# A change to a kernel

A Trainium2 kernel in raw Bass. Each change is traced through the code before it is run; then its result is given, and at the end why.

## The inputs

From the reference program:

~~~python
D_MODEL = 2048
BATCH = 1
SEQ = 256
DEPTH = 1
DEC_BATCH = 8
DEC_SEQ = 8
PAST_LEN = 2048
PAGE_SIZE = 128
N_META = 16
MIX_WIDTH = D_MODEL
GLA_WIDTH = MIX_WIDTH // 2
GLA_HEADS = 4
GLA_DV = GLA_WIDTH // GLA_HEADS
GLA_DK = GLA_DV // 2
GLA_KEY_WIDTH = GLA_HEADS * GLA_DK
GLA_RANK = 16
GLA_GATE_NORM = 16.0
GLA_CHUNK = 64
S5_WIDTH = MIX_WIDTH - GLA_WIDTH
S5_GROUP = 16
S5_GROUPS = S5_WIDTH // S5_GROUP
S5_STATE = 64
N_GROUPS = 4
EXPERTS_PER_GROUP = 8
N_EXPERTS = N_GROUPS * EXPERTS_PER_GROUP
EXPERT_HIDDEN = D_MODEL // 4
TOP_K = 2
EXPERT_BLOCK = 128
EPS = 1e-6
IN_COLS = 2 * GLA_KEY_WIDTH + 2 * GLA_WIDTH + GLA_RANK + S5_WIDTH
kernel_name = 'hymba_gla_s5_hmoe_step'
~~~

The reference program's inputs, by name, type and shape:

~~~text
x_prompt: float32 [1, 256, 2048]
x_sample: float32 [8, 8, 2048]
state_gla: float32 [1, 8, 4, 128, 256]
state_s5_re: float32 [1, 8, 64, 64]
state_s5_im: float32 [1, 8, 64, 64]
meta: float32 [16, 2048]
g_mix: float32 [1, 2048]
w_in: float32 [1, 2048, 4112]
w_gk2: float32 [1, 16, 512]
b_gk: float32 [1, 512]
g_gla: float32 [1, 4, 256]
lam_re: float32 [1, 64, 64]
lam_im: float32 [1, 64, 64]
log_dt: float32 [1, 64]
s5_b_re: float32 [1, 64, 64, 16]
s5_b_im: float32 [1, 64, 64, 16]
s5_c_re: float32 [1, 64, 16, 64]
s5_c_im: float32 [1, 64, 16, 64]
d_skip: float32 [1, 64, 16]
w_glu: float32 [1, 1024, 1024]
b_glu: float32 [1, 1024]
w_out: float32 [1, 2048, 2048]
g_ffn: float32 [1, 2048]
w_rg: float32 [1, 2048, 4]
b_rg: float32 [1, 4]
w_re: float32 [1, 4, 2048, 8]
b_re: float32 [1, 4, 8]
w_gate: float32 [1, 32, 2048, 512]
w_up: float32 [1, 32, 2048, 512]
w_down: float32 [1, 32, 512, 2048]
g_final: float32 [2048]
~~~

## The kernel

This version passes the check below. Parts that the changes do not touch are left out, as marked.

~~~python
import math
from contextlib import ExitStack
import concourse.bass as bass
from concourse import mybir
F32 = mybir.dt.float32
I32 = mybir.dt.int32
U32 = mybir.dt.uint32
BF16 = mybir.dt.bfloat16
ALU = mybir.AluOpType
ACT = mybir.ActivationFunctionType
AX = mybir.AxisListType
D = 2048
KT = D // 128
N_META, SEQ, NSEQ, DSEQ = 16, 256, 8, 8
NPRE = N_META + SEQ
NS = NSEQ * DSEQ
# ... lines 17 to 22 stand in the diff
NJ = G * P // 128
LC = 4
NCK, NPC, NCO, MC = T // LC, NPRE // LC, TO // LC, N_META // LC
NB = NJ // 4
CL = 32
NCP = (NPRE + CL - 1) // CL
PADT = NCP * CL - NPRE
NCS = NS // CL
NCH = NCP + NCS
SPC = CL // DSEQ
NG, EPG, NE, HID = 4, 8, 32, 512
CAP = 32
EPR = 4
SLOTS = EPR * CAP
# ... lines 37 to 42 left out
EPS = 1e-6
# ... lines 44 to 54 left out
TIDX = {t: i for i, t in enumerate(TILES)}
CHUNKS = ([("u", i) for i in range(4)] + [("q", i) for i in range(2)] + [("k", i) for i in range(2)]
          + [("v", i) for i in range(4)] + [("r", i) for i in range(4)] + [("glu", i) for i in range(4)]
          + [("out", i) for i in range(8)])
CIDX = {c: i for i, c in enumerate(CHUNKS)}
# ... lines 60 to 66 stand in the diff
S5_OUT = [h + 6 for h in S5_TURN]
class Steps:
    def __init__(self, eng, sem):
        self.eng, self.sem, self.n = eng, sem, 0
# ... lines 71 to 73 left out
    def sync(self):
        if self.n:
            self.eng.wait_ge(self.sem, self.n)
class Region:
    def __init__(self, arena, start, size):
        self.arena, self.at, self.end = arena, start, start + size
# ... lines 80 to 88 left out
def bc(ap, axis, n):
    shape = list(ap.shape)
    assert shape[axis] == 1
    shape[axis] = n
    return ap.broadcast_to(shape)
def build(nc, A):
    ctx = ExitStack()
    with ctx:
        def sem(name):
            return ctx.enter_context(nc.semaphore(name))
        arena = ctx.enter_context(nc.sbuf_tensor("arena", [128, ARENA], F32))
        ps = ctx.enter_context(nc.psum_tensor("ps", [128, 8, 512], F32))
# ... lines 101 to 108 left out
        BW = [r.take(2, 4, 128) for _ in range(2)]
        CA = [r.take(2, 4, 128) for _ in range(2)]
        AK, AKr = r.take(2, LC, NJ), r.take(2, LC - 1, NJ)
        dR, MAG4 = r.take(NJ), r.take(NJ)
        ra.take(16 * T)
        at_xn = ra.at
        xnT = ra.take(KT, T)
        at_u = ra.at
        U4 = ra.take(NB, 4, NCK)
        qT = ra.take(NCH, H, CL)
        kT = ra.take(NCH, H, CL)
# ... lines 120 to 125 left out
        wgk = ra.take(H * DK)
        ra.take(KT * RANK)
        gmask32 = ra.take(384)
        glu_t = [Region(arena, ra.at - 384, 384).take(TO), Region(arena, at_g - T, T).take(TO)]
        xr = arena[0:XT_ROWS, at_v:at_v + 3 * D].rearrange("p (t d) -> p t d", t=3)
        r = Region(arena, at_g, NCH * H * CL)
        h0 = r.take(2, NSEQ, NJ)
# ... lines 133 to 174 left out
        lam_ld = r.take(2, 128, parts=NJ)
        st_ld = r.take(4, 128)
        b_ld = r.take(2, NJ * GC)
        prm = r.take(21, NJ)
# ... lines 179 to 181 left out
        Gm = [r.take(4, 128) for _ in range(2)]
# ... lines 183 to 185 left out
        vec_ld = r.take(128, parts=20)
        d_ld = r.take(LC, 32, parts=NJ)
        ldt_ld = r.take(2, parts=NJ)
        ldt_x = r.take(2, P, parts=NJ)
# ... lines 190 to 195 left out
        S = r.take(H, DV)
        BP = r.take(2, NJ, 32)
# ... lines 198 to 200 left out
        cmaskS = r.take(128)
        qmask = r.take(SPC, CL)
        s5mask = r.take(NCK)
        gmask8 = r.take(256)
        wa = r.take(KT, 32)
# ... lines 206 to 214 left out
        ident = r.take(128)
        cmaskP = r.take(128)
        hmask = r.take(H)
        hsmask = r.take(H * SPC)
        gmix = r.take(KT)
# ... lines 220 to 222 left out
        vecs = arena[:, at_vec:at_vec + 20]
        smask = r.take(SPC)
# ... lines 225 to 265 left out
        logT = Region(arena, at_b + D, 2 * TO).take(2, TO, parts=NL)
        ovcmp = r.take(EPR * NOP, NE)
        ovf = r.take(EPR * NOP)
        hjunk = Region(arena, at_d + 6144 + 1024, 256).take(256)
# ... lines 270 to 277 stand in the diff
        s5_loaded = sem("s5_loaded")
        ldt_loaded = sem("ldt_loaded")
        c_loaded = sem("c_loaded")
        masks_made = sem("masks_made")
        ident_made = sem("ident_made")
        pool_steps, act_steps, dve_steps = sem("pool_steps"), sem("act_steps"), sem("dve_steps")
        xn_scaled = [sem(f"xn_scaled{t}") for t in range(3)]
        lam_loaded = sem("lam_loaded")
        vec_loaded = sem("vec_loaded")
        ldt_spread = sem("ldt_spread")
        vec_ready = sem("vec_ready")
        xn_turned = sem("xn_turned")
        xn_ready = sem("xn_ready")
        prm_turned = sem("prm_turned")
        prm_ready = sem("prm_ready")
        h0_ready = sem("h0_ready")
        dt_ready = sem("dt_ready")
        arg_ready = sem("arg_ready")
        trig_ready = sem("trig_ready")
# ... lines 297 to 390 left out
        XB = (2, 3, 5, 6)
        OB = ((0, 1, 4), (5, 6, 7))
        FB = (5, 7)
        TR = [128, 128, 64]
        BU = (2, 3)
        (LR, LI, LDT, DT, X, TH, N_, R_, T1, T2, CARG, MAG, SI, CO, ABR, ABI, DEN, RDEN, FR, FI) = range(20)
        def pr(i):
            return prm[:, i, :]
        par = prm[:, 20, 8:10]
# ... lines 400 to 412 left out
        def _(sp):
# ... lines 414 to 416 left out
            xp, xs = A["x_prompt"][0], A["x_sample"].rearrange("b t d -> (b t) d")
            def load_chunk(n):
                kind, i = CHUNKS[n]
                if n >= 2:
                    k0, i0 = CHUNKS[n - 2]
                    if k0 == "out":
                        sp.wait_ge(wout_done, 3 * (i0 + 1))
                    else:
                        sp.wait_ge(proj_done, TIDX[(k0, 2 * i0 + 1)] + 1)
                if kind == "glu":
                    src, dst = w_glu[:, :, 256 * i:256 * i + 256], ring[n % 2][:, 0:2048]
                elif kind == "out":
                    src, dst = w_out[:, :, 256 * i:256 * i + 256], ring[n % 2]
                else:
# ... lines 431 to 456 stand in the diff
            sp.dma_start(wa[:, :, 0:RANK], w_in[:, :, OFF_A:OFF_A + RANK]).then_inc(small_loaded, 16)
            for n in range(2, CIDX[("out", 2)]):
                load_chunk(n)
                if n == CIDX[("r", 3)]:
                    sp.wait_ge(h_used, NB)
                    for s_ in range(SPC):
                        sp.dma_start(sstate[0][:, s_], A["state_gla"][0, s_].rearrange("h k v -> k h v"))\
                          .then_inc(ss_loaded[0], 16)
                if n == CIDX[("glu", 2)]:
                    sp.wait_ge(proj_done, TIDX[("glu", 0)])
                    for s_ in range(SPC):
                        sp.dma_start(sstate[1][:, s_], A["state_gla"][0, SPC + s_].rearrange("h k v -> k h v"))\
                          .then_inc(ss_loaded[1], 16)
            def expert_weights(e, first, pieces, fine=False):
                step = 1 if fine else 2
                for j in pieces[::step]:
                    if j < 8:
                        name, at = ("w_gate", "w_up")[j // 2 % 2], 2 * (j // 4) + j % 2
                        src, used = A[name][0].rearrange("e (p k) n -> e p (k n)", k=KT), 4 * (j // 4) + 2 * (j % 2) + 2
                    else:
                        src, at, used = A["w_down"][0].rearrange("e (p k) n -> e p (k n)", k=4), j - 8, j + 1
                    if not fine:
                        used += 2 if j < 8 else 1
                    if first is not None:
                        sp.wait_ge(weights_used, 12 * first + (used - 12))
# ... lines 482 to 484 left out
            sp.wait_ge(st_added, 2 * st_count(NCH))
            sp.dma_start(A["new_gla_prompt"][0, 0].rearrange("h k v -> k h v"), S).then_inc(s_stored, 16)
# ... lines 487 to 489 left out
            for i in range(2, 8):
                load_chunk(CIDX[("out", i)])
                if i == 2:
                    sp.wait_ge(mix_gla, 2 * (NCH - 1))
                    sp.wait_ge(states_stored, 32)
# ... lines 495 to 498 left out
            sp.wait_ge(small_done, 1)
# ... lines 500 to 510 left out
            for t in range(3):
                sp.wait_ge(fin_ready, t + 1)
                sp.dma_start(outs[t], hn[0:TR[t], t, :]).then_inc(y_stored, 16)
            sp.wait_ge(y_scattered, 32)
        @block.gpsimd
        def _(pool):
            gp = nc.gpsimd
            st = Steps(pool, pool_steps)
            def keep(ap, pattern, base, mult, count=masks_made):
                st.sync()
                return gp.affine_select(out=ap, in_=ap, compare_op=ALU.is_ge, fill=0.0, base=base,
                                        pattern=pattern, channel_multiplier=mult)
            st(gp.memset(ident, 1.0))
# ... lines 524 to 571 stand in the diff
                st(gp.tensor_tensor(o, a, b, ALU.add))
            def sub(o, a, b):
                st(gp.tensor_tensor(o, a, b, ALU.subtract))
            pool.wait_ge(prm_ready, 1)
            pool.wait_ge(dt_ready, 1)
            mul(pr(X), pr(LR), pr(DT))
            mul(pr(TH), pr(LI), pr(DT))
            mul(pr(T1), pr(LR), pr(LR))
            mul(pr(T2), pr(LI), pr(LI))
            st.sync()
            gp.tensor_tensor(pr(DEN), pr(T1), pr(T2), ALU.add).then_inc(arg_ready, 1)
# ... lines 583 to 591 left out
            st(gp.tensor_scalar(pr(T1), pr(N_), TWO_PI_3, None, ALU.mult))
            sub(pr(R_), pr(R_), pr(T2))
            st.sync()
            sub(pr(R_), pr(R_), pr(T1))
            st.sync()
            st(gp.tensor_scalar(pr(R_), pr(R_), 3.1415925, -3.1415925, ALU.min, ALU.max))
            st.sync()
            st(gp.tensor_scalar(pr(T1), pr(R_), 0.0, None, ALU.min))
            st(gp.tensor_scalar(pr(T2), pr(R_), 0.0, None, ALU.max))
            st.sync()
# ... lines 602 to 607 stand in the diff
            mul(ab_im, pr(MAG), pr(SI))
            st.sync()
            st(gp.tensor_scalar(pr(N_), ab_re, -1.0, None, ALU.add))
            mul(pr(T2), ab_im, pr(LI))
            mul(pr(FI), ab_im, pr(LR))
            st.sync()
            mul(pr(T1), pr(N_), pr(LR))
            mul(pr(FR), pr(N_), pr(LI))
            st.sync()
            sub(pr(FI), pr(FI), pr(FR))
            add(pr(T1), pr(T1), pr(T2))
            st.sync()
            pool.wait_ge(dt_ready, 2)
# ... lines 621 to 640 stand in the diff
                er, ei = (bc(x.unsqueeze(2), 2, w) for x in e)
                st.sync()
                mul(t[0], a[0], er)
                mul(t[1], a[1], ei)
                mul(t[2], a[0], ei)
                mul(t[3], a[1], er)
# ... lines 647 to 661 left out
            pool.wait_ge(h0_ready, 1)
# ... lines 663 to 683 left out
            pool.sem_inc(tables_ready, 1)
            pool.wait_ge(xn_turned, 12)
# ... lines 686 to 688 left out
            pool.sem_inc(masks_made, 1)
# ... lines 690 to 692 left out
            for r_, name in enumerate(("re", "im")):
                pool.dma_start(A[f"new_s5_{name}_prompt"].rearrange("l b (j g) p -> (l b j) (g p)", g=2),
                               hlT[0:NJ, 3 * r_, :]).then_inc(stores, 16)
                dst = A[f"new_s5_{name}_sample"].rearrange("l b (j g) p -> (l b j) (g p)", g=2)
# ... lines 697 to 753 left out
            pool.sem_inc(rconst, 1)
# ... lines 755 to 757 left out
            pool.dma_start(gfin, A["g_final"].rearrange("(a d) -> a d", a=1).broadcast_to([128, D])).then_inc(gfin_loaded, 16)
# ... lines 759 to 782 left out
            pool.indirect_dma_start(out=A["y_prompt"].rearrange("b t (x d) -> (b t x) d", x=4),
                                    out_offset=bass.IndirectOffsetOnAxis(ap=row_p, axis=0), in_=yq, in_offset=None,
                                    bounds_check=4 * SEQ - 1, oob_is_err=False).then_inc(y_scattered, 16)
            pool.indirect_dma_start(out=A["y_sample"].rearrange("b t (x d) -> (b t x) d", x=4),
                                    out_offset=bass.IndirectOffsetOnAxis(ap=row_s, axis=0), in_=yq, in_offset=None,
                                    bounds_check=4 * NS - 1, oob_is_err=False).then_inc(y_scattered, 16)
        @block.scalar
# ... lines 790 to 836 stand in the diff
                    out = CT[:, i // 2, 4 * (i % 2):4 * (i % 2) + 4, :].rearrange("p c x -> p (c x)")
                    sc.activation(out, ps[:, CB[i], :], ACT.Copy).then_inc(ct_ready, 1)
            def copy_weights(c):
# ... lines 840 to 842 left out
                for r_ in range(2):
                    sc.activation(BW[c % 2][:, r_].rearrange("p q s -> p (q s)"), ps[:, WB[r_], :], ACT.Copy)\
                      .then_inc(bt_ready, 1)
            def decay(c):
                if c == 0:
                    act.wait_ge(trig_ready, 4)
                    act.wait_ge(masks_made, 1)
                if c >= 2:
                    act.wait_ge(scanned, 2 * (c - 1))
                for q in range(4):
                    j = 4 * c + q
                    sc.activation(dec[c % 2][:, q], s5mask, ACT.Copy, scale=MAG4[:, j:j + 1]).then_inc(dec_ready, 1)
            def keep_last(c):
                act.wait_ge(rotated, 2 * (c + 1))
                act.wait_ge(h0_ready, 1)
# ... lines 858 to 862 left out
                for r_ in range(2):
                    sc.activation(hp[:, r_, :, NPC:NCK:DSEQ // LC],
                                  h0[:, r_, :, 4 * c:4 * c + 4].rearrange("p s q -> p q s"), ACT.Copy).then_inc(hl_saved, 1)
# ... lines 866 to 872 left out
            def evacuate(p):
                kind, i = TILES[p]
                act.wait_ge(proj_done, p + 1)
                src = ps[:, p % 2, 0:T]
# ... lines 877 to 881 left out
                elif kind == "a":
                    act.wait_ge(xn_turned, 12)
                    sc.activation(aT, src, ACT.Copy).then_inc(proj_read, 1)
                elif kind in "qkv":
                    if kind == "v" and i == 0:
                        act.wait_ge(xn_turned, 12)
                    if kind == "v":
                        h_, dst = i // 2, vT[:, i % 2].rearrange("p c (h i) -> p c h i", i=CL)
                    else:
                        h_, dst = i, qT if kind == "q" else kT
                    scale = DK ** -0.5 if kind == "q" else 1.0
                    st(sc.activation(dst[:, 0, h_, PADT:CL], src[:, 0:N_META], ACT.Copy, scale=scale))
                    sc.activation(dst[:, 1:, h_, :], src[:, N_META:].rearrange("p (c i) -> p c i", i=CL), ACT.Copy,
                                  scale=scale).then_inc(proj_read, 1)
                elif kind == "gk":
                    act.wait_ge(scanned, 2 * NB)
                    act.wait_ge(hl_saved, 2 * NB)
                    act.wait_ge(vec_ready, 2)
# ... lines 900 to 902 left out
                elif kind == "r":
                    sc.activation(rT[:, i, :], src[:, 0:TO], ACT.Silu).then_inc(proj_read, 1)
                else:
                    if i >= 2:
                        act.wait_ge(mix_s5, i - 1)
                    sc.activation(glu_t[i % 2], src[:, 0:TO], ACT.Sigmoid, bias=bglu[:, i:i + 1]).then_inc(proj_read, 1)
            def gates():
# ... lines 910 to 915 left out
                sc.activation(flat[2], flat[2], ACT.Exp, scale=-1.0).then_inc(gate_abs, 1)
# ... lines 917 to 919 left out
                sc.activation(flat[1], flat[0], ACT.Exp, scale=1.0 / 16).then_inc(gate_exp, 1)
                sc.activation(flat[2], flat[2], ACT.Exp, scale=-1.0 / 16).then_inc(gate_exp, 1)
                act.wait_ge(gate_b, 5)
                sc.activation(flat[0], flat[0], ACT.Exp, scale=1.0 / 16).then_inc(gate_exp, 1)
            def copy_v(c):
# ... lines 925 to 927 left out
                sc.activation(Vn[c % 2], ps[:, 4, 0:DV], ACT.Copy).then_inc(v_copied, 1)
            def read_o(c):
                if c >= 1:
                    act.wait_ge(o_done, c)
                    st(sc.activation(junk, ps[:, 6, 0:DV], ACT.Square, accum_out=gss[:, c - 1:c]))
                    sc.activation(o_all[:, c - 1, :], ps[:, 6, 0:DV], ACT.Copy).then_inc(o_read, 1)
            def scale_o(chunks):
# ... lines 935 to 940 stand in the diff
                    for c in range(NB):
                        if S5_TURN[c] == h_:
                            copy_weights(c)
# ... lines 944 to 958 left out
                if TILES[p] == ("glu", 5):
                    act.wait_ge(o_sqrt, 1)
                    sc.activation(gss[:, 0:NCH - 1], gss[:, 0:NCH - 1], ACT.Sqrt).then_inc(o_sqrt, 1)
# ... lines 962 to 969 left out
            for i in range(2):
                act.wait_ge(hl_turned, i + 1)
                sc.activation(hlT[:, 3 * i:3 * i + 3, :], ps[:, 2 + i, 0:384].rearrange("p (a b) -> p a b", b=128),
                              ACT.Copy).then_inc(hl_copied, 1)
            load_table(ACT.Sqrt)
            for i in range(8):
                for t in range(3):
# ... lines 977 to 979 left out
                    sc.activation(hjunk[0:TR[t]], hrow[0:TR[t], t, 256 * i:256 * i + 256], ACT.Square,
                                  accum_out=ssp[0:TR[t], t, i:i + 1]).then_inc(h_ss, 1)
            act.wait_ge(h_rstd, 1)
            sc.activation(ssum[:, 0:3], ssum[:, 0:3], ACT.Sqrt).then_inc(h_rstd, 1)
            for n in range(12):
                t, g_ = n // 4, n % 4
                act.wait_ge(hn_turned, n + 1)
                sc.activation(hnT[:, 4 * g_:4 * g_ + 4, 128 * t:128 * t + TR[t]],
                              ps[:, XB[n % 4], 0:4 * TR[t]].rearrange("p (k t) -> p k t", k=4), ACT.Copy).then_inc(hnT_ready, 1)
# ... lines 989 to 995 left out
            def expert(m, i, inputs, last=False):
# ... lines 997 to 1008 left out
                for x in range(2):
                    sc.activation(Os[CAP * i:CAP * i + CAP, 512 * x:512 * x + 512],
                                  ps[CAP * x:CAP * x + CAP, 6 + i % 2, :], ACT.Copy).then_inc(out_a, 1)
# ... lines 1012 to 1035 left out
            def token_root(t):
# ... lines 1037 to 1040 left out
                sc.activation(ssum[0:TR[t], 8 + t:9 + t], ssum[0:TR[t], 8 + t:9 + t], ACT.Sqrt).then_inc(fin_rstd[t], 1)
# ... lines 1042 to 1048 left out
            load_table(ACT.Silu)
            act.wait_ge(hsel_done, 1)
            sc.activation(hsel, ps[:, 6, :], ACT.Copy).then_inc(hsel_copied, 1)
            expert(m_last, 3, None, True)
            load_table(ACT.Sqrt)
            act.wait_ge(yq_ready, 1)
            act.wait_ge(sc_done, 6 * m_last + 6)
            sc.activation(Os[:, 0:512], yq, ACT.Square, accum_out=ssq[:, 0:1]).then_inc(yq_ss, 1)
            act.wait_ge(yq_root, 1)
            sc.activation(ssq[:, 1:2], ssq[:, 1:2], ACT.Sqrt).then_inc(yq_root, 1)
        @block.vector
# ... lines 1060 to 1091 stand in the diff
                for g2 in range(2):
                    st(ve.tensor_scalar(pv[:, :, g2, :], c_ld[:, r_], par[:, g2:g2 + 1], 1.0 if r_ == 0 else -1.0,
                                        ALU.mult, ALU.mult))
            st.sync()
            dve.sem_inc(pad_ready, 1)
            def powers_b(c):
                js = slice(4 * c, 4 * c + 4)
                a = [bc(AKr[:, r_, :, js].rearrange("p k q -> p q k").unsqueeze(3), 3, 32) for r_ in range(2)]
                b = [bc(BP[:, r_, js, :].unsqueeze(2), 2, LC - 1) for r_ in range(2)]
                o = [pad4[:, r_, :, 0:LC - 1, :] for r_ in range(2)]
# ... lines 1102 to 1114 left out
                dve.sem_inc(pad_ready, 1)
# ... lines 1116 to 1278 left out
            def add_states(c):
                sample = c >= NCP
                for s_ in range(SPC if sample else 1):
                    dve.wait_ge(st_done, st_count(c) + (4 * (s_ // 2) + 3 + s_ % 2 if sample else 2))
                    for h_ in range(H):
                        b_, at = state_bank(c, s_, h_)
                        if sample:
                            dst = sstate[c - NCP][:, s_, h_]
                            dcol = eb[:, c, h_, DSEQ * s_ + DSEQ - 1:DSEQ * s_ + DSEQ]
                        else:
                            dst, dcol = S[:, h_], eb[:, c, h_, CL - 1:CL]
# ... lines 1290 to 1316 left out
            for c in range(NCH - 1):
                for hf in range(2):
                    n = 2 * c + hf
                    dve.wait_ge(o_turned, n + 1)
                    dst = mixT[:, hf:8:2, CL * c:CL * c + CL]
# ... lines 1322 to 1324 left out
            for i in range(8):
                for t in range(3):
                    dve.wait_ge(wout_done, 3 * i + t + 1)
                    if t < 2:
                        d_ = hrow[:, t, 256 * i:256 * i + 256]
                        ve.tensor_tensor(d_, d_, ps[:, OB[i % 2][t], 0:256], ALU.add).then_inc(h_added, 1)
                    else:
                        d_ = hrow[0:NS, t, 256 * i:256 * i + 128]
                        st(ve.tensor_tensor(d_, d_, ps[0:NS, OB[i % 2][t], 0:128], ALU.add))
                        d_ = hrow[0:NS, t, 256 * i + 128:256 * i + 256]
# ... lines 1335 to 1452 left out
            def to_diagonals():
                for t in range(3):
                    for k in range(4):
                        src = (destf, ewt)[k // 2][0:TR[t], t, k % 2:k % 2 + 1]
# ... lines 1457 to 1478 left out
            def add_part(m, i, last=False):
# ... lines 1480 to 1482 left out
                d_ = hrow[0:TR[t], t, 1024 * j:1024 * j + 1024]
# ... lines 1484 to 1616 left out
            ve.tensor_scalar(ssq[:, 1:2], ps[:, 1, 2:3], 1.0 / D, EPS, ALU.mult, ALU.add).then_inc(yq_root, 1)
            dve.wait_ge(yq_root, 2)
            ve.reciprocal(ssq[:, 2:3], ssq[:, 1:2]).then_inc(yq_root, 1)
# ... lines 1620 to 1625 left out
        def _(pe):
            te = nc.tensor
            pe.wait_ge(ident_made, 1)
            pe.wait_ge(lam_loaded, 32)
# ... lines 1630 to 1639 stand in the diff
                if n >= 4:
                    pe.wait_ge(xn_ready, n - 3)
                for k in range(4):
# ... lines 1643 to 1654 stand in the diff
                    for x in range(4):
                        mm = te.transpose(ps[:, CB[i], 128 * x:128 * x + 128], pad[:, i // 2, 4 * (i % 2) + x, :], ident)
                    mm.then_inc(pad_turned, 1)
            def s5_turn(c):
                pe.wait_ge(pad_ready, c + 2)
                if c == 0:
                    pe.wait_ge(ct_ready, 4)
                    pe.wait_ge(h0_ready, 1)
                    pe.wait_ge(vec_ready, 2)
# ... lines 1664 to 1674 left out
            def s5_in(c):
# ... lines 1676 to 1678 left out
                te.transpose(ps[:, YB[c % 2], TO:TO + 128], KT_, ident).then_inc(pad_turned, 1)
# ... lines 1680 to 1719 left out
            def gla_back(c):
# ... lines 1721 to 1727 left out
                if sample:
                    pe.wait_ge(ss_loaded[c - NCP], 16 * SPC)
                if not sample:
                    states(c, 0, (0, 1)).then_inc(st_done, 1)
                if c:
                    te.matmul(ps[:, 6, 0:DV], PTm[c % 2], Vn[c % 2], start=True, stop=False, skip_group_check=True)
                    for s_ in range(SPC if sample else 1):
                        for h_ in range(H):
                            rows = slice(CL * h_, CL * h_ + CL)
# ... lines 1737 to 1746 left out
            def states(c, s_, heads):
                for h_ in heads:
                    rows = slice(CL * h_, CL * h_ + CL)
# ... lines 1750 to 1752 left out
            def sample_states(c, s_):
# ... lines 1754 to 1756 left out
                states(c, s_, (0, 1)).then_inc(st_done, 1)
                states(c, s_ + 1, (0, 1)).then_inc(st_done, 1)
                pe.wait_ge(st_done, n + 1)
                states(c, s_, (2, 3)).then_inc(st_done, 1)
                pe.wait_ge(st_done, n + 2)
                states(c, s_ + 1, (2, 3)).then_inc(st_done, 1)
            def gla_half(h_):
                for c in range(NCH):
                    if c >= NCP and GLA_BACK[c] + 1 == h_:
                        sample_states(c, 2)
                    if GLA_BACK[c] == h_:
                        gla_back(c)
# ... lines 1769 to 1774 stand in the diff
                if p >= 2:
                    pe.wait_ge(proj_read, p - 1)
                n = CIDX[(kind, i // 2)] if kind in ("u", "q", "k", "v", "r", "glu") else None
# ... lines 1778 to 1814 left out
            for c in range(NCH - 1):
                pe.wait_ge(o_scaled, c + 1)
                for hf in range(2):
# ... lines 1818 to 1820 left out
                    te.transpose(ps[:, XB[n % 4], 0:128], o_all[:, c, 128 * hf:128 * hf + 128], ident).then_inc(o_turned, 1)
# ... lines 1822 to 1908 left out
            def add_back(m, i, last=False):
                t, j = i // 2, i % 2
                b_ = 2 if last and i % 2 else 4
                rows = slice(0, SLOTS - CAP if last else SLOTS)
# ... lines 1913 to 2064 left out
~~~

## The check

Each version is built for the chip and then run in the instruction-level simulator with its race detector on. The run must end, and the outputs must be finite and agree with the reference within bounds. A version can fail by a data race, a semaphore race, a deadlock, NaN or inf, wrong values, a read of memory that it has not written, or a refusal by the build. The simulator fills memory that was never written with NaN and refuses most reads of bytes that still belong to an earlier tile.

## Change 1, to the kernel above

~~~diff
--- before.py
+++ after.py
@@ -17,6 +17,7 @@
 T = NPRE + NS
 TO = SEQ + NS
 XT_ROWS = T // 3
+XW = 256
 H, DK, DV = 4, 128, 256
 RANK = 16
 G, P, GC = 64, 64, 16
@@ -60,7 +61,7 @@
 COL0 = {"u": OFF_U, "q": OFF_Q, "k": OFF_K, "v": OFF_V, "r": OFF_R}
 GLA_FRONT = [2 * TIDX[("r", 5)] + c for c in range(6)] + [2 * TIDX[("glu", c)] for c in range(5)]
 GLA_BACK = [f + 1 for f in GLA_FRONT]
-C_TILE = 2
+STATE_TILE, C_TILE = 1, 2
 S5_TURN = [12 + 5 * c for c in range(NB)]
 S5_IN = [h + 2 for h in S5_TURN]
 S5_KEEP = [h + 4 for h in S5_TURN]
@@ -270,8 +271,8 @@
         xss = Region(arena, at_g + 1024, 16).take(2, 3)
         x_loaded = [sem(f"x_loaded{t}") for t in range(3)]
         ring_loaded = [sem("ring_loaded0"), sem("ring_loaded1")]
-        xn_sq, xn_mean = sem("xn_sq"), sem("xn_mean")
-        xn_sqrt, xn_rstd = sem("xn_sqrt"), sem("xn_rstd")
+        xn_sq, xn_sqrt, xn_rstd = sem("xn_sq"), sem("xn_sqrt"), sem("xn_rstd")
+        xn_ready_act = sem("xn_ready_act")
         s_stored, states_stored = sem("s_stored"), sem("states_stored")
         gmix_loaded = sem("gmix_loaded")
         small_loaded = sem("small_loaded")
@@ -431,26 +432,32 @@
                     c0 = COL0[kind] + 256 * i
                     src, dst = w_in[:, :, c0:c0 + 256], ring[n % 2]
                 sp.dma_start(dst.rearrange("p (k n) -> p k n", n=256), src).then_inc(ring_loaded[n % 2], 16)
-            sp.dma_start(ldt_ld, A["log_dt"][0].rearrange("(j g) -> j g", g=2)).then_inc(ldt_loaded, 16)
-            for r_, name in enumerate(("lam_re", "lam_im")):
-                sp.dma_start(lam_ld[:, r_, :], A[name][0].rearrange("(j g) p -> j (g p)", g=2)).then_inc(lam_loaded, 16)
-            sp.dma_start(xr[0:N_META, 0, :], A["meta"]).then_inc(x_loaded[0], 16)
-            sp.dma_start(xr[N_META:XT_ROWS, 0, :], xp[0:96, :]).then_inc(x_loaded[0], 16)
-            sp.dma_start(xr[:, 1, :], xp[96:208, :]).then_inc(x_loaded[1], 16)
-            sp.dma_start(xr[0:48, 2, :], xp[208:256, :]).then_inc(x_loaded[2], 16)
-            sp.dma_start(xr[48:112, 2, :], xs).then_inc(x_loaded[2], 16)
+            def load_rows(dst, src, t):
+                for b in range(2):
+                    d_, s_ = (v.rearrange("r (a b w) -> b r a w", b=2, w=XW)[b] for v in (dst, src))
+                    sp.dma_start(d_, s_).then_inc(x_loaded[t], 16)
+            load_rows(xr[0:N_META, 0, :], A["meta"], 0)
+            load_rows(xr[N_META:XT_ROWS, 0, :], xp[0:96, :], 0)
+            load_rows(xr[:, 1, :], xp[96:208, :], 1)
+            load_rows(xr[0:48, 2, :], xp[208:256, :], 2)
+            load_rows(xr[48:112, 2, :], xs, 2)
             load_chunk(0)
+            for r_, name in enumerate(("s5_b_re", "s5_b_im")):
+                src = A[name][0].rearrange("(j g) p c -> (g p) j c", g=2)
+                sp.dma_start(b_ld[:, r_, :].rearrange("p (j c) -> p j c", c=GC), src).then_inc(s5_loaded, 16)
+            sp.dma_start(vec_ld[0:8], A["g_gla"][0].rearrange("h (m p) -> (h m) p", p=128)).then_inc(vec_loaded, 16)
+            sp.dma_start(d_ld, bc(A["d_skip"][0].rearrange("(j g) x -> j (g x)", g=2).unsqueeze(1), 1, LC))\
+                .then_inc(vec_loaded, 16)
+            sp.dma_start(vec_ld[8:12], A["b_gk"][0].rearrange("(h p) -> h p", p=128)).then_inc(vec_loaded, 16)
+            sp.dma_start(vec_ld[12:20], A["b_glu"][0].rearrange("(c p) -> c p", p=128)).then_inc(vec_loaded, 16)
             for r_, name in enumerate(("state_s5_re", "state_s5_im")):
                 src = A[name][0].rearrange("b (j g) p -> (b j) (g p)", g=2)
                 for m in range(2):
-                    sp.dma_start(st_ld[:, 2 * r_ + m, :], src[128 * m:128 * m + 128, :]).then_inc(s5_loaded, 16)
-            for r_, name in enumerate(("s5_b_re", "s5_b_im")):
-                src = A[name][0].rearrange("(j g) p c -> (g p) j c", g=2)
-                sp.dma_start(b_ld[:, r_, :].rearrange("p (j c) -> p j c", c=GC), src).then_inc(s5_loaded, 16)
-            load_chunk(1)
+                    sp.dma_start(st_ld[:, 2 * r_ + m, :], src[128 * m:128 * m + 128, :]).then_inc(c_loaded, 16)
             for r_, name in enumerate(("s5_c_re", "s5_c_im")):
                 src = A[name][0].rearrange("(c g) x p -> (g x) c p", g=8)
                 sp.dma_start(c_ld[:, r_], src).then_inc(c_loaded, 16)
+            load_chunk(1)
             sp.wait_ge(masks_made, 1)
             for x in range(4):
                 sp.dma_start(wgk[32 * x:32 * x + RANK], A["w_gk2"][0]).then_inc(small_loaded, 16)
@@ -524,48 +531,6 @@
             st(keep(ident, [[-1, 128]], 0, 1))
             st.sync()
             keep(ident, [[1, 128]], 0, -1).then_inc(ident_made, 1)
-            for m, w in ((cmaskP, CL), (cmaskS, DSEQ)):
-                st(gp.memset(m, 1.0))
-                st(keep(m, [[1, 128]], 0, -1))
-                st(keep(m, [[-w, 128 // w], [0, w]], 0, 1))
-            for m, w in ((hmask, CL), (hsmask, DSEQ)):
-                st(gp.memset(m, 1.0))
-                st(keep(m, [[-w, 128 // w]], 0, 1))
-                st(keep(m, [[w, 128 // w]], w - 1, -1))
-            st.sync()
-            st(gp.tensor_tensor(hsmask[:, 0:2 * SPC], hsmask[:, 0:2 * SPC], hsmask[:, 2 * SPC:], ALU.add))
-            st.sync()
-            st(gp.tensor_tensor(smask, hsmask[:, 0:SPC], hsmask[:, SPC:2 * SPC], ALU.add))
-            st(gp.memset(qmask, 1.0))
-            st(keep(qmask, [[-DSEQ, SPC], [1, CL]], 0, 0))
-            st(keep(qmask, [[DSEQ, SPC], [-1, CL]], DSEQ - 1, 0))
-            st(gp.memset(s5mask, 1.0))
-            st(gp.memset(gmask32, 1.0))
-            st(gp.memset(gmask8, 1.0))
-            st.sync()
-            st(gp.memset(s5mask[:, 0:1], 0.0))
-            st(gp.memset(s5mask[:, NPC:NCK:DSEQ // LC], 0.0))
-            st(gp.memset(gmask32[:, 0:384:CL], 0.0))
-            st(gp.memset(gmask8[:, 0:256:DSEQ], 0.0))
-            m8 = prm[:, 20, 0:8]
-            st(gp.memset(m8, 1.0))
-            st(keep(m8, [[-GC, 8]], 0, 1))
-            st(keep(m8, [[GC, 8]], GC - 1, -1))
-            st.sync()
-            p4 = prm[:, 20, 10:14]
-            m8v = m8.rearrange("p (a g) -> p a g", g=2)
-            st(gp.tensor_tensor(p4.rearrange("p (a g) -> p a g", g=2), m8v[:, 0:2], m8v[:, 2:4], ALU.add))
-            st.sync()
-            st(gp.tensor_tensor(par, p4[:, 0:2], p4[:, 2:4], ALU.add))
-            for m in (qT, kT):
-                st(gp.memset(m[:, 0, :, 0:PADT], 0.0))
-            st(gp.memset(BP, 0.0))
-            st(gp.memset(wgk, 0.0))
-            st(gp.memset(wa[:, :, RANK:], 0.0))
-            for b in range(2):
-                st(gp.memset(Gm[b], 0.0))
-            st.sync()
-            pool.sem_inc(masks_made, 1)
             def mul(o, a, b):
                 st(gp.tensor_tensor(o, a, b, ALU.mult))
             def add(o, a, b):
@@ -602,6 +567,48 @@
             sub(pr(T2), pr(T2), pr(T1))
             st.sync()
             gp.tensor_scalar(pr(CARG), pr(T2), -1.0, math.pi / 2, ALU.mult, ALU.add).then_inc(arg_ready, 1)
+            for m, w in ((cmaskP, CL), (cmaskS, DSEQ)):
+                st(gp.memset(m, 1.0))
+                st(keep(m, [[1, 128]], 0, -1))
+                st(keep(m, [[-w, 128 // w], [0, w]], 0, 1))
+            for m, w in ((hmask, CL), (hsmask, DSEQ)):
+                st(gp.memset(m, 1.0))
+                st(keep(m, [[-w, 128 // w]], 0, 1))
+                st(keep(m, [[w, 128 // w]], w - 1, -1))
+            st.sync()
+            st(gp.tensor_tensor(hsmask[:, 0:2 * SPC], hsmask[:, 0:2 * SPC], hsmask[:, 2 * SPC:], ALU.add))
+            st.sync()
+            st(gp.tensor_tensor(smask, hsmask[:, 0:SPC], hsmask[:, SPC:2 * SPC], ALU.add))
+            st(gp.memset(qmask, 1.0))
+            st(keep(qmask, [[-DSEQ, SPC], [1, CL]], 0, 0))
+            st(keep(qmask, [[DSEQ, SPC], [-1, CL]], DSEQ - 1, 0))
+            st(gp.memset(s5mask, 1.0))
+            st(gp.memset(gmask32, 1.0))
+            st(gp.memset(gmask8, 1.0))
+            st.sync()
+            st(gp.memset(s5mask[:, 0:1], 0.0))
+            st(gp.memset(s5mask[:, NPC:NCK:DSEQ // LC], 0.0))
+            st(gp.memset(gmask32[:, 0:384:CL], 0.0))
+            st(gp.memset(gmask8[:, 0:256:DSEQ], 0.0))
+            m8 = prm[:, 20, 0:8]
+            st(gp.memset(m8, 1.0))
+            st(keep(m8, [[-GC, 8]], 0, 1))
+            st(keep(m8, [[GC, 8]], GC - 1, -1))
+            st.sync()
+            p4 = prm[:, 20, 10:14]
+            m8v = m8.rearrange("p (a g) -> p a g", g=2)
+            st(gp.tensor_tensor(p4.rearrange("p (a g) -> p a g", g=2), m8v[:, 0:2], m8v[:, 2:4], ALU.add))
+            st.sync()
+            st(gp.tensor_tensor(par, p4[:, 0:2], p4[:, 2:4], ALU.add))
+            for m in (qT, kT):
+                st(gp.memset(m[:, 0, :, 0:PADT], 0.0))
+            st(gp.memset(BP, 0.0))
+            st(gp.memset(wgk, 0.0))
+            st(gp.memset(wa[:, :, RANK:], 0.0))
+            for b in range(2):
+                st(gp.memset(Gm[b], 0.0))
+            st.sync()
+            pool.sem_inc(masks_made, 1)
             pool.wait_ge(trig_ready, 4)
             ab_re, ab_im = AK[:, 0, 0], AK[:, 1, 0]
             mul(ab_re, pr(MAG), pr(CO))
@@ -621,20 +628,9 @@
             mul(pr(FI), pr(FI), pr(RDEN))
             mul(pr(FR), pr(T1), pr(RDEN))
             st.sync()
-            pool.wait_ge(s5_loaded, 16 * 6)
+            pool.sem_inc(trig_ready, 1)
             tb = Region(arena, at_d + 1344 + 16, 1456)
             ta, tc = tb.take(NJ, GC), tb.take(NJ, GC)
-            bv = [b_ld[:, r_, :].rearrange("p (j c) -> p j c", c=GC) for r_ in range(2)]
-            fr, fi = (bc(pr(x).unsqueeze(2), 2, GC) for x in (FR, FI))
-            for r_ in range(2):
-                st.sync()
-                mul(ta, fr, bv[r_])
-                mul(tc, fi, bv[1 - r_])
-                st.sync()
-                padv = BP[:, r_].rearrange("p j (g x) -> p j g x", g=2)
-                for g2 in range(2):
-                    rows = slice(64 * g2, 64 * g2 + 64)
-                    st(gp.tensor_tensor(padv[rows, :, g2, :], ta[rows], tc[rows], ALU.subtract if r_ == 0 else ALU.add))
             tw = [x.rearrange("p j c -> p (j c)")[:, 256 * i:256 * i + 256] for x in (ta, tc) for i in range(2)]
             def cmul(o, a, e, w):
                 t = [x[:, 0:NJ * w].rearrange("p (j w) -> p j w", w=w) for x in tw]
@@ -790,47 +786,58 @@
         def _(act):
             sc = nc.scalar
             st = Steps(act, act_steps)
+            act.dma_start(ldt_ld, A["log_dt"][0].rearrange("(j g) -> j g", g=2)).then_inc(ldt_loaded, 16)
+            for r_, name in enumerate(("lam_re", "lam_im")):
+                act.dma_start(lam_ld[:, r_, :], A[name][0].rearrange("(j g) p -> j (g p)", g=2)).then_inc(lam_loaded, 16)
             act.dma_start(gmix, A["g_mix"][0].rearrange("(p k) -> p k", k=KT)).then_inc(gmix_loaded, 16)
-            act.dma_start(vec_ld[0:8], A["g_gla"][0].rearrange("h (m p) -> (h m) p", p=128)).then_inc(vec_loaded, 16)
-            act.dma_start(d_ld, bc(A["d_skip"][0].rearrange("(j g) x -> j (g x)", g=2).unsqueeze(1), 1, LC))\
-                .then_inc(vec_loaded, 16)
-            act.dma_start(vec_ld[8:12], A["b_gk"][0].rearrange("(h p) -> h p", p=128)).then_inc(vec_loaded, 16)
-            act.dma_start(vec_ld[12:20], A["b_glu"][0].rearrange("(c p) -> c p", p=128)).then_inc(vec_loaded, 16)
             act.wait_ge(ident_made, 1)
             def load_table(func):
                 st.sync()
                 st(sc.activation(warm, ident[0:1, 0:1], func))
-            load_table(ACT.Sqrt)
-            def square(t):
-                act.wait_ge(x_loaded[t], (32, 16, 32)[t])
-                ejunk = arena[0:XT_ROWS, D * t:D * t + D]
-                sc.activation(ejunk, xr[:, t, :], ACT.Square, accum_out=xss[0:XT_ROWS, 0, t:t + 1]).then_inc(xn_sq, 1)
-            def root(t):
-                act.wait_ge(xn_mean, t + 1)
-                sc.activation(xss[0:XT_ROWS, 0, t:t + 1], xss[0:XT_ROWS, 0, t:t + 1], ACT.Sqrt).then_inc(xn_sqrt, 1)
-            square(0)
-            root(0)
-            square(1)
-            root(1)
-            square(2)
-            root(2)
-            act.wait_ge(xn_rstd, 2)
-            sc.activation(xr[:, 1, :], xr[:, 1, :], ACT.Copy, scale=xss[0:XT_ROWS, 1, 1:2]).then_inc(xn_scaled[1], 1)
+            load_table(ACT.Exp)
             act.wait_ge(prm_turned, 1)
             sc.activation(prm[:, LR:LDT + 1, :], ps[:, 4, 0:3 * NJ].rearrange("p (a j) -> p a j", a=3), ACT.Copy)\
               .then_inc(prm_ready, 1)
-            sc.activation(dR, ps[:, 4, 4 * NJ:5 * NJ], ACT.Copy).then_inc(vec_ready, 1)
-            sc.activation(vecs, ps[:, 4, 3 * NJ:3 * NJ + 20], ACT.Copy).then_inc(vec_ready, 1)
             act.wait_ge(prm_ready, 1)
             sc.activation(pr(DT), pr(LDT), ACT.Exp).then_inc(dt_ready, 1)
-            act.wait_ge(prm_turned, 2)
-            act.wait_ge(xn_turned, 12)
-            sc.activation(h0.rearrange("p r b j -> p (r b j)"), ps[:, 7, :], ACT.Copy).then_inc(h0_ready, 1)
+            load_table(ACT.Sqrt)
+            def square(t):
+                act.wait_ge(x_loaded[t], (64, 32, 64)[t])
+                if t == 2:
+                    act.wait_ge(xn_sq, 1)
+                ejunk = arena[0:XT_ROWS, D * (t % 2):D * (t % 2) + D]
+                sc.activation(ejunk, xr[:, t, :], ACT.Square, accum_out=xss[0:XT_ROWS, 0, t:t + 1]).then_inc(xn_sq, 1)
+            def root(t):
+                act.wait_ge(xn_rstd, 2 * t + 1)
+                sc.activation(xss[0:XT_ROWS, 0, t:t + 1], xss[0:XT_ROWS, 0, t:t + 1], ACT.Sqrt).then_inc(xn_sqrt, 1)
+            def part(n):
+                t, g = n // 4, n % 4
+                act.wait_ge(gmix_loaded, 16)
+                act.wait_ge(xn_turned, n + 1)
+                for k in range(4):
+                    x = sc.activation(xnT[:, 4 * g + k, XT_ROWS * t:XT_ROWS * t + XT_ROWS],
+                                      ps[:, XB[n % 4], XT_ROWS * k:XT_ROWS * k + XT_ROWS], ACT.Copy,
+                                      scale=gmix[:, 4 * g + k:4 * g + k + 1])
+                x.then_inc(xn_ready_act, 1)
+            for t in range(3):
+                square(t)
+                root(t)
+            act.wait_ge(xn_rstd, 6)
+            sc.activation(xr[:, 2, :], xr[:, 2, :], ACT.Copy, scale=xss[0:XT_ROWS, 1, 2:3]).then_inc(xn_scaled[2], 1)
+            load_table(ACT.Exp)
             act.wait_ge(arg_ready, 2)
             sc.activation(pr(MAG), pr(X), ACT.Exp).then_inc(trig_ready, 1)
             sc.activation(MAG4, pr(X), ACT.Exp, scale=float(LC)).then_inc(trig_ready, 1)
+            part(9)
+            part(11)
             sc.activation(pr(SI), pr(R_), ACT.Sin).then_inc(trig_ready, 1)
             sc.activation(pr(CO), pr(CARG), ACT.Sin).then_inc(trig_ready, 1)
+            def copy_states():
+                act.wait_ge(prm_turned, 2)
+                sc.activation(dR, ps[:, 4, 4 * NJ:5 * NJ], ACT.Copy).then_inc(vec_ready, 1)
+                sc.activation(vecs, ps[:, 4, 3 * NJ:3 * NJ + 20], ACT.Copy).then_inc(vec_ready, 1)
+                act.wait_ge(xn_turned, 12)
+                sc.activation(h0.rearrange("p r b j -> p (r b j)"), ps[:, 7, :], ACT.Copy).then_inc(h0_ready, 1)
             def copy_c():
                 for i in range(4):
                     act.wait_ge(pad_turned, i + 1)
@@ -935,6 +942,8 @@
                 for c in chunks:
                     sc.activation(o_all[:, c, :], o_all[:, c, :], ACT.Copy, scale=gss[:, 16 + c:17 + c]).then_inc(o_scaled, 1)
             for p in range(len(TILES)):
+                if p == STATE_TILE:
+                    copy_states()
                 if p == C_TILE:
                     copy_c()
                 for h_ in (2 * p, 2 * p + 1):
@@ -1060,32 +1069,53 @@
         def _(dve):
             ve = nc.vector
             st = Steps(dve, dve_steps)
-            def root_inverse(t):
+            def mean(t):
                 v = xss[0:XT_ROWS, 0, t:t + 1]
                 dve.wait_ge(xn_sq, t + 1)
-                ve.tensor_scalar(v, v, 1.0 / D, EPS, ALU.mult, ALU.add).then_inc(xn_mean, 1)
+                ve.tensor_scalar(v, v, 1.0 / D, EPS, ALU.mult, ALU.add).then_inc(xn_rstd, 1)
+            def inverse(t):
                 dve.wait_ge(xn_sqrt, t + 1)
-                ve.reciprocal(xss[0:XT_ROWS, 1, t:t + 1], v).then_inc(xn_rstd, 1)
+                ve.reciprocal(xss[0:XT_ROWS, 1, t:t + 1], xss[0:XT_ROWS, 0, t:t + 1]).then_inc(xn_rstd, 1)
             def scale(t):
-                dve.wait_ge(xn_rstd, t + 1)
+                dve.wait_ge(xn_rstd, 2 * t + 2)
                 ve.tensor_scalar(xr[:, t, :], xr[:, t, :], xss[0:XT_ROWS, 1, t:t + 1], None, ALU.mult).then_inc(xn_scaled[t], 1)
-            dve.wait_ge(ldt_loaded, 16)
-            ve.tensor_copy(ldt_x, bc(ldt_ld.unsqueeze(2), 2, P)).then_inc(ldt_spread, 1)
-            root_inverse(0)
-            scale(0)
-            root_inverse(1)
-            root_inverse(2)
-            scale(2)
-            dve.wait_ge(gmix_loaded, 16)
-            for n in range(12):
+            def part(n):
                 t, g = n // 4, n % 4
                 dve.wait_ge(xn_turned, n + 1)
                 ve.tensor_tensor(xnT[:, 4 * g:4 * g + 4, XT_ROWS * t:XT_ROWS * t + XT_ROWS],
                                  ps[:, XB[n % 4], 0:4 * XT_ROWS].rearrange("p (k t) -> p k t", k=4),
                                  bc(gmix[:, 4 * g:4 * g + 4].unsqueeze(2), 2, XT_ROWS), ALU.mult).then_inc(xn_ready, 1)
+            dve.wait_ge(ldt_loaded, 16)
+            ve.tensor_copy(ldt_x, bc(ldt_ld.unsqueeze(2), 2, P)).then_inc(ldt_spread, 1)
+            for t in range(2):
+                mean(t)
+                inverse(t)
+                scale(t)
+            dve.wait_ge(gmix_loaded, 16)
+            part(0)
+            mean(2)
+            part(1)
+            inverse(2)
+            for n in (2, 3, 4, 5, 6, 7, 8, 10):
+                part(n)
             dve.wait_ge(arg_ready, 1)
             ve.reciprocal(pr(RDEN), pr(DEN)).then_inc(dt_ready, 1)
-            dve.wait_ge(c_loaded, 32)
+            dve.wait_ge(trig_ready, 5)
+            dve.wait_ge(s5_loaded, 16 * 2)
+            dve.wait_ge(masks_made, 1)
+            ta, tc = (x.rearrange("p r q s -> p (r q s)")[:, 0:NJ * GC].rearrange("p (j c) -> p j c", c=GC) for x in BW)
+            bv = [b_ld[:, r_, :].rearrange("p (j c) -> p j c", c=GC) for r_ in range(2)]
+            fr, fi = (bc(pr(x).unsqueeze(2), 2, GC) for x in (FR, FI))
+            for r_ in range(2):
+                st.sync()
+                st(ve.tensor_tensor(ta, fr, bv[r_], ALU.mult))
+                st(ve.tensor_tensor(tc, fi, bv[1 - r_], ALU.mult))
+                st.sync()
+                padv = BP[:, r_].rearrange("p j (g x) -> p j g x", g=2)
+                for g2 in range(2):
+                    half = slice(64 * g2, 64 * g2 + 64)
+                    st(ve.tensor_tensor(padv[half, :, g2, :], ta[half], tc[half], ALU.subtract if r_ == 0 else ALU.add))
+            dve.wait_ge(c_loaded, 96)
             dve.wait_ge(masks_made, 1)
             for r_ in range(2):
                 pv = pad[:, r_].rearrange("p c (g x) -> p c g x", g=2)
@@ -1630,10 +1660,7 @@
             for r_ in range(2):
                 te.transpose(ps[:, 4, NJ * r_:NJ * r_ + NJ], lam_ld[:, r_, :], ident[0:NJ, 0:NJ])
             pe.wait_ge(ldt_spread, 1)
-            te.transpose(ps[:, 4, 2 * NJ:3 * NJ], ldt_x.rearrange("j g p -> j (g p)"), ident[0:NJ, 0:NJ])
-            pe.wait_ge(vec_loaded, 64)
-            te.transpose(ps[:, 4, 3 * NJ:3 * NJ + 20], vec_ld, ident[0:20, 0:20])
-            te.transpose(ps[:, 4, 4 * NJ:5 * NJ], d_ld.rearrange("j i x -> j (i x)"), ident[0:NJ, 0:NJ]).then_inc(prm_turned, 1)
+            te.transpose(ps[:, 4, 2 * NJ:3 * NJ], ldt_x.rearrange("j g p -> j (g p)"), ident[0:NJ, 0:NJ]).then_inc(prm_turned, 1)
             for n in range(12):
                 t, g = n // 4, n % 4
                 pe.wait_ge(xn_scaled[t], 1)
@@ -1643,12 +1670,17 @@
                     mm = te.transpose(ps[:, XB[n % 4], XT_ROWS * k:XT_ROWS * k + XT_ROWS],
                                       xr[:, t, 4 * g + k:D:KT], ident[0:XT_ROWS, 0:XT_ROWS])
                 mm.then_inc(xn_turned, 1)
-                if n == 11:
-                    pe.wait_ge(s5_loaded, 16 * 6)
-                    for m in range(4):
-                        mm = te.transpose(ps[:, 7, 128 * m:128 * m + 128], st_ld[:, m, :], ident)
-                    mm.then_inc(prm_turned, 1)
-            pe.wait_ge(xn_ready, 12)
+            pe.wait_ge(xn_ready, 10)
+            pe.wait_ge(xn_ready_act, 2)
+            def turn_states():
+                pe.wait_ge(prm_ready, 1)
+                pe.wait_ge(vec_loaded, 64)
+                te.transpose(ps[:, 4, 3 * NJ:3 * NJ + 20], vec_ld, ident[0:20, 0:20])
+                te.transpose(ps[:, 4, 4 * NJ:5 * NJ], d_ld.rearrange("j i x -> j (i x)"), ident[0:NJ, 0:NJ])
+                pe.wait_ge(c_loaded, 96)
+                for m in range(4):
+                    mm = te.transpose(ps[:, 7, 128 * m:128 * m + 128], st_ld[:, m, :], ident)
+                mm.then_inc(prm_turned, 1)
             def turn_c():
                 pe.wait_ge(pad_ready, 1)
                 for i in range(4):
@@ -1769,6 +1801,8 @@
                     if GLA_FRONT[c] == h_:
                         gla_front(c)
             for p, (kind, i) in enumerate(TILES):
+                if p == STATE_TILE:
+                    turn_states()
                 if p == C_TILE:
                     turn_c()
                 gla_half(2 * p)
~~~

### Trace

1. The hunks in the diff's order.
   - Constants: `XW = 256`, `STATE_TILE = 1`.
   - Semaphores: `xn_mean` goes, `xn_ready_act` comes.
   - SP: x rows load in halves. `b_ld`, `vec_ld`, `d_ld`, `st_ld`, `c_ld` are reordered, and `st_ld` now counts on `c_loaded`.
   - Pool: the mask block moves behind `arg_ready` 2. The `BP` build leaves, and `trig_ready` gets a fifth increment.
   - ACT: loads `ldt_ld` and `lam_ld`, squares into two junk areas, scales row block 2, does parts 9 and 11, and has `copy_states` at tile 1.
   - DVE: `mean`/`inverse`/`scale`/`part` with ten parts, then the `BP` build with scratch in `BW`.
   - PE: vector and state transposes (banks 4, 7) move into `turn_states` at tile 1.

2. Row loads. `"r (a b w) -> b r a w"` with b=2, w=256 splits 2048 into a=4, so both sides are [r, 4, 256] and the two halves cover all columns. Block 0 has two calls of two DMAs (64), block 1 has 32, block 2 has 64. `square` waits `(64, 32, 64)[t]`, exactly the full totals.

3. Other DMA counts. `lam_loaded` is 32 and `ldt_loaded` 16, both now from ACT and matching their waits. `vec_loaded` gets four DMAs, 64. `s5_loaded` gets two, and DVE waits 32. `c_loaded` gets four states and two c loads, 96, and both PE and DVE wait 96. No wait can be met by a partial sum.

4. The first chain: can it stall? PE transposes lam after `ident_made` and `lam_loaded`, then ldt after `ldt_spread`, giving `prm_turned` 1. DVE's first act is `ldt_x` after `ldt_loaded`. ACT takes `prm_turned` 1, copies prm (`prm_ready`), and does the exp (`dt_ready` 1). Nothing there needs ACT's later instructions.

5. `xn_rstd` by hand. t=0: mean makes it 1, ACT root waits 1, inverse makes it 2, scale waits 2. t=1: 3, then 4. t=2: `part(0)` needs `xn_turned` 1, which needs only `xn_scaled[0]` and the PE start. Then mean makes 5, `part(1)`, inverse makes 6. ACT's `root(2)` waits 5 and its scaling waits 6. All increments come from DVE in its order. PE at n=8 waits `xn_scaled[2]`, which ACT supplies after 6. There is no cycle.

6. Junk reuse: `square(2)` writes columns 0:2048, the same as `square(0)`. `act.wait_ge(xn_sq, 1)` stands in front. `root(1)` has also waited on `xn_rstd` 3, which follows `xn_sq` 2. The junk range 0:4096 is a subset of the former 0:6144. The in-place scale of `xr[:, 2]` comes after the square's read, through `xn_sq` 3, mean and inverse.

7. PE's bank reuse. `n >= 4` waits `xn_ready >= n - 3`. DVE issues parts 0 to 7 in order, then 8 and 10. n=4 needs 1 (part 0, bank 2); n=9 needs 6 (part 5, bank 3); n=11 needs 8 (part 7, bank 6). The skipped parts 9 and 11 have no later transpose in the loop. After it come `xn_ready` 10 and `xn_ready_act` 2, which sum to 12 parts.

8. Do ACT and DVE meet in a bank? Part 9 is bank 3, part 11 bank 6; DVE's 8 and 10 are banks 2 and 5. They are distinct, and PE writes a bank only before the matching `xn_turned`. In `part` on ACT only the last of four activations increments. The Trainium skill's page on TensorE states that ACT is strict FIFO, and the old `evacuate` also publishes two copies with the last one's increment. The per-partition `scale=gmix[...]` is a legal [P,1] operand, and ACT waits `gmix_loaded`.

9. Does ACT wait for something behind itself? Part 9 comes after `arg_ready` 2. Pool reaches that from `prm_ready` and `dt_ready` 1, with no DVE result in the printed chain. `arg_ready` 1 lets DVE do `RDEN` after its parts, giving `dt_ready` 2. That increment cannot meet Pool's wait for 1 early, since it follows Pool's own `DEN`. SI and CO follow part 11, giving `trig_ready` 4.

10. Moved masks. Pool makes them between `arg_ready` 2 and `trig_ready` 4 and ends with `st.sync()` and `masks_made`. SP waits `masks_made` before `wgk` and `wa`, and neither Pool nor its suppliers need SP for that. `par` is read by DVE after `masks_made` 1. ACT's mask reader `decay` waits too. `prm[:, 20]` is apart from LR..FI.

11. `BP` build on DVE. `trig_ready` 5 comes from Pool after `st.sync()` behind the FR and FI writes, and Pool has itself waited for 4, so the fifth is unambiguous. Zeroed `BP` is covered by `masks_made`. `BW[i]` holds 2*4*128 = 1024 per partition, and 512 are used. `st.sync()` stands before each read of `ta`/`tc` and before their overwrite at r_=1. The later `st.sync()` precedes `pad_ready` 1.
    Can ACT's `copy_weights(0)` overwrite `BW` early? Its data comes from `s5_turn(0)`, which waits `pad_ready` 2. That lies behind the sync, given that the hidden start of `copy_weights` waits for those transposes.

12. Pool's lost wait `s5_loaded, 96`. Its remaining work uses AK and scratch `tb`, not `b_ld`. Formerly trig also followed `prm_turned` 2, so `st_ld` and `vec_ld` had been read before `tb` and AK were written. Now PE may still be reading them at tile 1. The bases of those regions are left out, so an overlap cannot be shown or excluded here. The same holds for `BW` against `st_ld`.

13. `turn_states`. Bank 4 columns 96 to 147 are written after `prm_ready` 1, when ACT has finished reading columns 0:96, so no collision. Bank 7 has no earlier printed user. ACT's `copy_states` waits `prm_turned` 2. Tile 0 is in bank 0, tile 1 in bank 1.
    Turning c at tile 2 waits only `pad_ready` 1, which does not imply `copy_states` is done. A bank 4 or 7 in `CB` would then collide. `CB` is left out. Bank 7 was likewise not ordered there before, but bank 4 was, through `dt_ready` and `arg_ready`. `s5_turn(0)` waits `h0_ready` and `vec_ready` 2.

14. Later readers. Pool's `h0_ready` wait now depends on tile 1; PE reaches it with tile 0's chunk and `c_loaded`, both issued by SP before its `masks_made` wait. `gk` waits `vec_ready` 2. Readers of `dR` are not printed. `copy_states` writes dR, vecs, h0 in ACT's FIFO, so any reader behind `h0_ready` is covered.

15. Weighing. Every printed count balances and no cycle appears. The riskiest new access is DVE's `BP` build, closed by `trig_ready` 5, `masks_made` 1 and the `st.sync()` before `pad_ready`. The residual risk is that the delayed reads of `st_ld`/`vec_ld` and banks 4 and 7 meet a hidden alias, which would be a data race. The forecast is a pass.

Verdict before the run: it passes the check (chance of passing: 69 in 100).

### Result

The version was refused by the build.

~~~text
AssertionError: Cannot rearrange SBTensorHandle or PSumTensorHandle across different partitions
  line 413, in build: @block.sync
  line 439, in _: load_rows(xr[0:N_META, 0, :], A["meta"], 0)
  line 437, in load_rows: d_, s_ = (v.rearrange("r (a b w) -> b r a w", b=2, w=XW)[b] for v in (dst, src))
  line 437, in <genexpr>: d_, s_ = (v.rearrange("r (a b w) -> b r a w", b=2, w=XW)[b] for v in (dst, src))
~~~

## Trying a fix

The message refuses `v.rearrange("r (a b w) -> b r a w", b=2, w=XW)[b]` at the first call, `load_rows(xr[0:N_META, 0, :], A["meta"], 0)`. The generator applies one pattern to both sides, and `dst` is a slice of `xr`, which lies in SBUF. There `r` is the partition dimension, and the pattern puts `b`, a piece of the 2048 columns, in front of it. The index `[b]` would remove that axis again, but the rearrange is refused first. Trace step 2 checked only shape and coverage. A repair has to keep `r` first and pick the half from a later axis. Reordering within the helper covers all five calls and keeps their ten DMAs and counts. The `(g p) j c` patterns reorder only DRAM sources; no other printed SBUF pattern in the change moves the partition dimension.

~~~diff
--- before.py
+++ after.py
@@ -435,5 +435,5 @@
             def load_rows(dst, src, t):
                 for b in range(2):
-                    d_, s_ = (v.rearrange("r (a b w) -> b r a w", b=2, w=XW)[b] for v in (dst, src))
+                    d_, s_ = (v.rearrange("r (a b w) -> r b a w", b=2, w=XW)[:, b] for v in (dst, src))
                     sp.dma_start(d_, s_).then_inc(x_loaded[t], 16)
             load_rows(xr[0:N_META, 0, :], A["meta"], 0)
~~~

With `r` first the partition dimension stays in place, and `[:, b]` leaves [r, 4, 256] on both sides, the same bytes as intended. Each call still issues two DMAs, so the waits for 64, 32 and 64 hold. The patch adds no count and no space. The main risk is a fault behind the refusal: the scratch in `BW`, the delayed reads of `st_ld` and `vec_ld`, or a bank in `CB`, all resting on left-out lines. A pass is somewhat more likely. Chance of passing: 64 in 100.

The patched version passed the check.

The pass confirms that `r` kept first with `[:, b]` is accepted, and that the waits and regions behind the refusal hold in the simulator; the patched version was not run on a chip. The patch cures the fault for the check and gives up nothing of the change. "Trace step 2 checked only shape and coverage" is false: it also checked the totals, "Block 0 has two calls of two DMAs (64)". The forecast's risks were guesses at left-out lines.

## Why change 1 failed

The rule comes from the build's message: a `rearrange` of an SBTensorHandle or PSumTensorHandle may not move the partition axis out of dim 0, whatever index follows. The Trainium skill's page on DMA supports the form, since the partition of an SBUF-side access pattern is taken from dim 0 alone. Before the change the row loads sliced `xr` directly, as in `xr[:, 1, :]`, and rearranged nothing there.

On a chip. The build refuses this version, so no program exists and nothing reaches a chip.

The trace in hindsight. Step 2 went wrong. It worked out the final shape, the column coverage and the semaphore totals, and did not examine the view that `rearrange` forms before `[b]`. The printed code showed what to look for: `xr` is `arena[0:XT_ROWS, ...]`, so `r` is the partition axis. The neighbouring SBUF rearrange `dst.rearrange("p (k n) -> p k n", n=256)` keeps that axis first, while `"(j g) p c -> (g p) j c"` stands on a DRAM array.

Step 9 also slipped, without effect on the result. It found no DVE result in the chain to `arg_ready` 2, but `prm_ready` follows `prm_turned` 1, which PE gives only after DVE's `ldt_spread`, as step 4 says. That copy is DVE's first act, so no cycle follows. Step 13 also gives the bank 4 columns wrongly as 96 to 147: with `NJ` at 32 the two transposes write columns 96 to 115 and 128 to 159. Both ranges are still written after `prm_ready` 1, so its conclusion there holds. The possible alias of step 12 and the bank question of step 13 stand unchanged in the patched version, which ran clean in the simulator.

To carry over. When a change adds a `rearrange` of an SBTensorHandle or PSumTensorHandle in raw Bass, as here one applied to both sides of a DMA, check each intermediate view of that operand on its own: its partition axis must stay first, even if a following index would restore the order.
